# A change to a kernel

A Trainium2 kernel in raw Bass. Each change is traced through the code before it is run; then its result is given, and at the end why.

## The inputs

From the reference program:

~~~python
D_MODEL = 1024
BATCH = 1
SEQ = 2048
DEPTH = 1
DEC_BATCH = 1
DEC_SEQ = 64
PAST_LEN = 1024
CHUNK = 64
N_BRANCH = 4
W_BR = D_MODEL // 2
GMLP_CHUNK = 128
GMLP_HEADS = 4
GMLP_HD = W_BR // GMLP_HEADS
CONV_K = 31
POOL_WINDOWS = (2, 4, 8, 16)
POOL_GROUPS = len(POOL_WINDOWS)
POOL_GD = W_BR // POOL_GROUPS
POOL_STATE = max(POOL_WINDOWS) - 1
SHORT_K = 3
N_PARTS = 12
N_IN = N_PARTS * W_BR + N_BRANCH * D_MODEL
SPLITS = tuple(W_BR * i for i in range(1, N_PARTS + 1))
EPS = 1e-6
kernel_name = 'hybrid_gated_branch_streaming_step'
_drawn_inputs = setup_inputs
def setup_inputs(seed: int = 0) -> dict:
    key = jax.random.key(seed)
    ks = jax.random.split(key, 22)
    n = jax.random.normal
    f32 = jnp.float32
    return {
        'x_prompt': n(ks[0], (BATCH, SEQ, D_MODEL), f32),
        'x_sample': n(ks[1], (DEC_BATCH, DEC_SEQ, D_MODEL), f32),
        'state_conformer_conv': 0.5 * n(ks[2], (DEPTH, DEC_BATCH, CONV_K - 1, W_BR), f32),
        'state_pool': n(ks[3], (DEPTH, DEC_BATCH, POOL_STATE, W_BR), f32),
        'state_short_conv': 0.5 * n(ks[4], (DEPTH, DEC_BATCH, SHORT_K - 1, W_BR), f32),
        'g_pre': 1.0 + 0.05 * n(ks[5], (DEPTH, D_MODEL), f32),
        'g_post': 1.0 + 0.05 * n(ks[6], (DEPTH, D_MODEL), f32),
        'w_in': n(ks[7], (DEPTH, D_MODEL, N_IN), f32) * D_MODEL ** -0.5,
        'b_gate': 0.02 * n(ks[8], (DEPTH, N_BRANCH * D_MODEL), f32),
        'ln_v_g': 1.0 + 0.05 * n(ks[9], (DEPTH, W_BR), f32),
        'ln_v_b': 0.02 * n(ks[10], (DEPTH, W_BR), f32),
        'w_s': n(ks[11], (DEPTH, GMLP_HEADS, GMLP_CHUNK, GMLP_CHUNK), f32) * GMLP_CHUNK ** -0.5,
        'b_s': 1.0 + 0.1 * n(ks[12], (DEPTH, GMLP_HEADS, GMLP_CHUNK), f32),
        'conv_b_w': n(ks[13], (DEPTH, CONV_K, W_BR), f32) * CONV_K ** -0.5,
        'conv_b_bias': 0.02 * n(ks[14], (DEPTH, W_BR), f32),
        'ln_b_g': 1.0 + 0.05 * n(ks[15], (DEPTH, W_BR), f32),
        'ln_b_b': 0.02 * n(ks[16], (DEPTH, W_BR), f32),
        'pool_w': n(ks[17], (DEPTH, POOL_GROUPS, POOL_GD, POOL_GD), f32) * POOL_GD ** -0.5,
        'pool_scale': 1.0 + 0.1 * n(ks[18], (DEPTH, W_BR), f32),
        'conv_d_w': n(ks[19], (DEPTH, SHORT_K, W_BR), f32) * SHORT_K ** -0.5,
        'w_branch': n(ks[20], (DEPTH, N_BRANCH, W_BR, D_MODEL), f32) * W_BR ** -0.5,
        'w_out': n(ks[21], (DEPTH, D_MODEL, D_MODEL), f32) * D_MODEL ** -0.5,
    }
def setup_inputs(seed=0):
    import zlib
    import numpy as np
    out = dict(_drawn_inputs(seed))
    spreads = {}
    factors = {'state_short_conv': 8.768,
     'b_gate': 8.0,
     'ln_v_b': 2.725,
     'conv_b_bias': 6.788,
     'ln_b_g': 3.954,
     'ln_b_b': 23.286,
     'state_pool': 3.302,
     'pool_scale': 3.015,
     'b_s': 3.374}
    for name, (base, spread) in spreads.items():
        noise = np.random.default_rng([zlib.crc32(name.encode()), seed]).standard_normal(out[name].shape)
        drawn = base * np.exp(spread * noise) if base else spread * noise
        out[name] = __import__('jax').numpy.asarray(drawn.astype(out[name].dtype))
    for name, factor in factors.items():
        out[name] = (out[name] * factor).astype(out[name].dtype)
    return out
~~~

## The kernel

This version passes the check below. Parts that the changes do not touch are left out, as marked.

~~~python
import concourse.bass as bass
from concourse import mybir
F32 = mybir.dt.float32
F32R = mybir.dt.float32r
ALU = mybir.AluOpType
ACT = mybir.ActivationFunctionType
P = 128
DM = 1024
WB = 512
SEQ = 2048
DEC = 64
KT = DM // P
CT = WB // P
CK = 31
CH = CK - 1
PH = 15
SH = 2
EPS = 1e-6
BLK = 512
NBLK = SEQ // BLK
# ... lines 21 to 28 stand in the diff
    UNIT0[_n], MAIN0[_n] = _u, _m
    _u += _c
    _m += _c // 2 if _n[0] == "G" else _c
UPB, MAIN = _u, _m
NU = UPB * NBLK
A_U, A_V, A_Z, B_A, B_B, B_Z, C_X, C_Z, D_B, D_C, D_X, D_Z = range(12)
BRANCHES = [2, 0, 3, 1]
OUTBUF = [0, 1, 0, 1]
COLS = {}
# ... lines 38 to 44 stand in the diff
def half_unit(u):
    r = u % UPB
    return any(n[0] == "G" and UNIT0[n] <= r < UNIT0[n] + c and (r - UNIT0[n]) % 2 for n, c in SECTIONS)
def unit_tiles(u):
    return CT if half_unit(u) else KT
def side_jobs():
# ... lines 51 to 56 stand in the diff
                        ("H", 0 if last else 2)]:
            first[name, j + (name == "H")] = k
# ... lines 59 to 61 left out
SIDE = side_jobs()
def build(nc, x_t, w_main, w_branch, cols, rows, bs_rows, ws_t, mask_t, pool_w, ident_in,
# ... lines 64 to 66 left out
    def sb(name, shape, dt=F32, addr=None):
        n = 4
        for s in shape[1:]:
            n *= s
        if addr is None:
            addr = at[0]
            at[0] += (n + 31) // 32 * 32
        return nc.alloc_sbuf_tensor_at(name, list(shape), dt, offset=addr).ap()
    at[0] = (nc.sbuf_base + 31) // 32 * 32
    h_hi, h_lo = sb("h_hi", [P, KT, WMAX], F32R), sb("h_lo", [P, KT, WMAX], F32R)
# ... lines 77 to 83 left out
    cb = sb("cb", [P, CT, WMAX])
# ... lines 85 to 87 left out
    EL = PH + BLK + PH + DEC + 2
# ... lines 89 to 91 left out
    vT = sb("vT", [P, CT, WMAX], addr=a)
    a += CT * WMAX * 4
    win_a = sb("win_a", [P, EL], addr=a)
    pooled = [sb(f"pooled{b}", [P, WMAX], addr=a + EL * 4 + b * WMAX * 4) for b in range(2)]
    a = at[0]
    xr = sb("xr", [P, KT, WMAX])
    cpy = [sb(f"cpy{b}", [P, WMAX], addr=a + b * WMAX * 4) for b in range(2)]
# ... lines 99 to 104 stand in the diff
    sq_y = sb("sq_y", [P, WMAX], addr=a + EL * 4)
    tmp = sb("tmp", [P, WMAX])
    diag = sb("diag", [P, BLK // P + 1, P])
    ones = sb("ones", [P, P])
    mean_dm = sb("mean_dm", [P, 2])
    lnv_g_bc, lnv_b_bc = sb("lnv_g_bc", [P, WB]), sb("lnv_b_bc", [P, WB])
    bs_bc = sb("bs_bc", [P, CT, P])
    ws = sb("ws", [P, CT, P])
    poolw = sb("poolw", [P, CT, P])
    ident = sb("ident", [P, P])
    mean_mat = sb("mean_mat", [P, P])
# ... lines 116 to 124 left out
    acc = nc.alloc_psum_tensor("acc", [P, 2, 2, 512], F32).ap()
    side = nc.alloc_psum_tensor("side", [P, 2, 1024], F32).ap()
# ... lines 127 to 132 left out
    acc_free = [sem(f"acc_free{s}") for s in range(2)]
    side_done, side_free = sem("side_done"), sem("side_free")
    z_sig_ready, sig_used = sem("z_sig_ready"), sem("sig_used")
    cpy_used, ext_used = sem("cpy_used"), sem("ext_used")
    vn_ready, pooled_ready, sums_ready = sem("vn_ready"), sem("pooled_ready"), sem("sums_ready")
# ... lines 138 to 145 left out
    states_ready, states_stored, v_stored = sem("states_ready"), sem("states_stored"), sem("v_stored")
# ... lines 147 to 154 left out
    def accv(s, j):
        if j == NBLK - 1:
            return acc[:, s, :, 0:WMAX // 2]
        return acc[:, s, 0, :]
    def tv(ap, j):
        if j == NBLK - 1:
            return ap[:, 0:WMAX].rearrange("p (a b) -> p a b", a=2)
        return ap[:, 0:BLK]
# ... lines 163 to 167 left out
        for t0, n, c0 in segments(j, hist):
# ... lines 169 to 173 left out
    def side_pieces(j):
        return [(0, BLK), (BLK, DEC)] if j == NBLK - 1 else [(0, BLK)]
    def c1(name, i=0):
        return col[:, bass.ds(COLS[name] + i, 1)]
    def f(ap):
        return ap.bitcast(F32)
    TPB = BLK // P
# ... lines 181 to 183 left out
    def load_x(eng, j):
        for b in range(KT // 2):
            eng.dma_start(xr[:, 2 * b:2 * b + 2, 0:width(j)],
                          x_t[:, 2 * b:2 * b + 2, j * BLK:j * BLK + width(j)]).then_inc(x_loaded[b], 16)
    def each(eng, start, end, body):
        if end - start == 1:
            body(start)
        else:
            with eng.Fori(start, end) as i:
                body(i)
# ... lines 194 to 196 left out
    def _(sp):
        def load(u, r, src, n):
            if not isinstance(u, int) or u >= RING:
                sp.wait_ge(w_lo_done, u - RING + 1)
            sp.dma_start(w_raw[r % RING][:, 0:n], src).then_inc(w_landed[r % RING], 16)
        load_x(sp, 0)
        for b in range(KT // 2 - 1):
            sp.wait_ge(x_loaded[b], 16)
        for j in range(NBLK):
# ... lines 206 to 212 stand in the diff
                            if r % 2 == 0:
# ... lines 214 to 220 stand in the diff
                    def body(i):
                        for r in range(4):
                            src = w_main[bass.ds(MAIN0[name] + i * 4 + r, 1), :, :].rearrange("o p n -> (o p) n")
                            load(u0 + i * 4 + r, r, src, DM)
# ... lines 225 to 230 left out
    def _(pool):
        def lo(u, r, n, first=False):
# ... lines 233 to 236 left out
        def tick(u, r, like):
            if not isinstance(u, int) or u + AHEAD < NU:
                lo(u + AHEAD, r + AHEAD, unit_tiles(like + AHEAD) * P)
        powers = [0]
        def power(n, rows=P):
            powers[0] += 1
            pool.wait_ge(msq_ready, powers[0])
            pool.tensor_tensor(rstd[0:rows, 0:n], msq[0:rows, 0:n], nhalf[0:rows, 0:n],
                               ALU.pow).then_inc(rstd_ready, 1)
# ... lines 246 to 262 left out
        for j in range(NBLK):
            last = j == NBLK - 1
            for name, count in SECTIONS:
                u0 = j * UPB + UNIT0[name]
                def body(i, like=0):
# ... lines 268 to 295 stand in the diff
            pool.wait_ge(y_scaled, m // 2 + 1)
            pool.tensor_tensor(xr[:, m, :], xr[:, m, :], yT[:, m, :], ALU.add).then_inc(y_odd_ready, 1)
    @blk.scalar
    def _(act):
        def hi(u, r, n, first=False):
            s = r % RING
            act.wait_ge(w_landed[s], (u // RING + 1) * 16 if isinstance(u, int) else u)
            act.activation(w_hi[s][:, 0:n], w_raw[s][:, 0:n], ACT.Copy).then_inc(w_hi_done, 1)
        def tick(u, r, like):
            if isinstance(u, int) and u + AHEAD >= NU:
                return
            s = (r + AHEAD) % RING
            n = unit_tiles(like + AHEAD) * P
            if not isinstance(u, int) or u >= 1:
                act.wait_ge(acc_done, u)
            act.wait_ge(w_landed[s], (u - r) * (16 // RING) + ((r + AHEAD) // RING + 1) * 16)
            act.activation(w_hi[s][:, 0:n], w_raw[s][:, 0:n], ACT.Copy).then_inc(w_hi_done, 1)
        def done(u):
            act.wait_ge(acc_done, u + 1)
        def sigmoid(j, u, r, q, par, ready, bias=0.0):
            done(u)
# ... lines 317 to 322 stand in the diff
            a, b = Y_GROUPS[g]
            act.wait_ge(y_ready, j * KT + b)
            act.dma_start(y_t[:, a:b, j * BLK:j * BLK + width(j)], xr[:, a:b, 0:width(j)]).then_inc(y_stored, 16)
        def h_part(j, k):
            act.wait_ge(xs_ready, j * KT + k + 1)
            w = width(j)
            act.activation(h_hi[:, k, 0:w], xr[:, k, 0:w], ACT.Copy).then_inc(h_hi_done, 1)
        for dst, src in [(ident[:, :], ident_in), (col[:, :], cols)]:
# ... lines 331 to 338 left out
        for dst, src in [(bs_bc[:, :, :], bs_rows.partition_broadcast(P)),
                         (ws[:, :, :], ws_t), (tmp[:, 0:P], mask_t), (poolw[:, :, :], pool_w),
                         (smp_g[:, :, :], st_conv), (smp_c[:, :, :], st_pool), (smp_d[:, :, :], st_short),
                         (lnv_g_bc[:, :], rows[0:WB].partition_broadcast(P)),
                         (lnv_b_bc[:, :], rows[WB:2 * WB].partition_broadcast(P))]:
# ... lines 344 to 349 left out
        for j in range(NBLK):
# ... lines 351 to 371 left out
            u0 = ub + UNIT0["C"]
            for r in range(8):
# ... lines 374 to 376 left out
                if r % 4 < 2:
# ... lines 378 to 380 left out
                    pcs = pieces(j, PH)
                    for n, (t0, m, c0, b, a0) in enumerate(pcs):
# ... lines 383 to 389 stand in the diff
                c = r // 2
                tick(u, r, u)
                if r % 2 == 0:
                    done(u)
                    if j * 8 + c >= 2:
# ... lines 395 to 416 stand in the diff
                    u = u0 + i * 4 + r
                    tick(u, r, u0 + like * 4 + r)
                    if r == 0:
                        done(u)
# ... lines 421 to 442 stand in the diff
                tick(u, r, u)
                done(u)
                act.wait_ge(sig_used, q0 + 56 + r - 1)
                act.activation(tv(sig[r % 2], j), accv(r % 2, j), ACT.Square).then_inc(sq_ready, 1)
                act.activation(tv(yT[:, r, :], j), accv(r % 2, j), ACT.Copy,
                               scale=c1("g_post", r)).then_inc(acc_free[r % 2], 1)
# ... lines 449 to 460 left out
        for dst, src in [(conv_p, halo_g), (pool_p, halo_c), (short_p, halo_d),
                         (conv_s, smp_g), (pool_s, smp_c), (short_s, smp_d)]:
# ... lines 463 to 466 left out
    def _(dve):
# ... lines 468 to 495 left out
        def ready_at(s, half):
            dve.wait_ge(acc_free[s], half + 1)
# ... lines 498 to 507 left out
        def conv_step(j, t):
            dve.drain()
            for c in range(CT):
                for t0, n, c0 in segments(j, CH):
                    src = glu[:, c, bass.ds(c0 - CH + t, n)]
                    dst = cb[:, c, t0:t0 + n]
                    if isinstance(t, int) and t == 0:
                        dve.tensor_scalar(dst, src, c1("conv_w", c * CK), c1("conv_bias", c), ALU.mult, ALU.add)
                    else:
                        dve.scalar_tensor_tensor(dst, src, c1("conv_w", c * CK + t), dst, ALU.mult, ALU.add)
# ... lines 518 to 537 left out
        dve.drain().then_inc(side_free, 1)
        dve.wait_ge(const_loaded, 16 * 9)
# ... lines 540 to 545 stand in the diff
            w = width(j)
            dve.wait_ge(acc_done, ub + 2)
# ... lines 548 to 551 left out
            for c in range(CT):
# ... lines 553 to 555 left out
                for t0, m, c0, b, a0 in pieces(j, CH):
                    ins = dve.tensor_tensor(glu[:, c, c0:c0 + m], acc[:, 1, b, a0:a0 + m],
# ... lines 558 to 560 left out
                if j:
# ... lines 562 to 564 left out
                    else:
                        if c == 1:
                            dve.wait_ge(xres_loaded, 16 * j)
                            dve.wait_ge(side_done, k + 2)
                        for m in range(*Y_GROUPS[c - 1]):
                            y_chunk(j - 1, m, k + 1)
                        if c == 3:
                            dve.drain().then_inc(side_free, 1)
            dve.drain()
# ... lines 574 to 580 stand in the diff
            def v_tile(t):
                if t == TPB:
                    return side[0:DEC, (k + 2) % 2, 0:WB]
# ... lines 584 to 590 left out
            dve.tensor_scalar(msq[:, 0:TPB], mv[:, 0:TPB, 1], EPS, None, ALU.add).then_inc(msq_ready, 1)
# ... lines 592 to 594 left out
                dve.wait_ge(y_stored, 16 * len(Y_GROUPS) * j)
# ... lines 596 to 611 stand in the diff
                dve.drain()
                dve.bn_aggr(mv[0:DEC, TPB, :], stats[0:DEC, TPB, :])
                dve.drain()
                dve.tensor_scalar(msq[0:DEC, 0:1], mv[0:DEC, TPB, 1:2], EPS, None, ALU.add).then_inc(msq_ready, 1)
                msqs[0] += 1
# ... lines 617 to 623 stand in the diff
                length = BLK + PH + (PH + DEC if last else 0)
                ready_at(c % 2, (ub + UNIT0["C"]) // 2 + c // 2 * 2)
                src, bufs = e, [win_a, win_b]
                for s in range(c + 1):
# ... lines 628 to 632 left out
                    src = dst
# ... lines 634 to 650 left out
            for i in range(2):
# ... lines 652 to 656 left out
                    pool_chunk(c)
# ... lines 658 to 698 stand in the diff
                        half = i * 2 + (u0 // 2 + r)
                        ready_at(0, half)
                        dve.wait_ge(acc_done, i * 4 + (u0 + 2 * r + 2))
                        dst = merged[:, bass.ds(m, 1), 0:w].rearrange("p o w -> p (o w)")
                        if ph == 0:
                            dve.tensor_tensor(tv(dst, j), accv(1, j), tv(sig[r], j),
                                              ALU.mult).then_inc(acc_free[1], 1)
                            dve.drain().then_inc(sig_used, 1)
                        else:
                            dve.tensor_tensor(tv(tmp, j), accv(1, j), tv(sig[r], j),
                                              ALU.mult).then_inc(acc_free[1], 1)
                            dve.drain().then_inc(sig_used, 1)
                            dve.tensor_tensor(dst, dst, tmp[:, 0:w], ALU.add)
                            if ph == 3:
                                dve.drain()
                                split_merged(m)
                        if ph == 2 and not last:
                            if r == 0:
                                dve.wait_ge(x_loaded[i], 16 * (j + 2))
                            dve.drain()
                            dve.tensor_tensor(tmp[:, 0:wn], xr[:, m, 0:wn], xr[:, m, 0:wn], ALU.mult)
                            dve.drain()
                            add_square(sq_x, tmp, wn, m == 0)
# ... lines 722 to 729 stand in the diff
                    for i in range(start, end):
                        body(i)
                else:
                    each(dve, start, end, body)
            def split_merged(m):
                b, c = m // CT, m % CT
                src, hi, lo = merged[:, m, 0:w], merged_hi[b][:, c, 0:w], merged_lo[b][:, c, 0:w]
# ... lines 737 to 743 stand in the diff
                dve.tensor_copy(e[:, 0:SH], halo_d[:, i, :])
                if last:
                    dve.tensor_copy(e[:, SH + BLK:2 * SH + BLK], smp_d[:, i, :])
                half = u // 2 + 2 * i
                ready_at(0, half)
                dve.wait_ge(acc_done, u + 4 * i + 2)
                for t0, m, c0, b, a0 in pieces(j, SH):
                    ins = dve.tensor_tensor(e[:, c0:c0 + m], acc[:, 1, b, a0:a0 + m], cpy[par][:, t0:t0 + m],
# ... lines 752 to 754 left out
                for tap in range(3):
                    for t0, m, c0 in segments(j, SH):
                        src, dst = e[:, c0 - SH + tap:c0 - SH + tap + m], tmp[:, t0:t0 + m]
                        if tap == 0:
                            dve.tensor_scalar(dst, src, c1("short_w", i * 3), None, ALU.mult)
                        else:
                            dve.scalar_tensor_tensor(dst, src, c1("short_w", i * 3 + tap), dst, ALU.mult, ALU.add)
                    dve.drain()
# ... lines 763 to 805 stand in the diff
                                  ALU.mult).then_inc(ln_ready, 1)
            dve.drain().then_inc(side_free, 1)
            for c in range(CT):
                u = ub + UNIT0["Z"] + c
                dve.wait_ge(lnsig_ready, j * CT + c + 1)
                dve.tensor_scalar(cb[:, c, 0:w], cb[:, c, 0:w], c1("ln_g", c), c1("ln_b", c), ALU.mult, ALU.add)
                dve.drain()
# ... lines 813 to 825 stand in the diff
            if not last:
                rstd_rows(j + 1, SIDE["H", j + 1])
            merge(3, 1, 2)
            if not last:
                dve.wait_ge(side_done, SIDE["H", j + 1] + 2)
# ... lines 831 to 851 left out
    def _(pe):
        def run_unit(j, u, half, r, rhs_hi, rhs_lo, nk, per_k=None):
            s, slot = r % 2, r % RING
            if not isinstance(half, int) or half >= 1:
                pe.wait_ge(acc_free[s], half)
            pe.wait_ge(w_lo_done, u + 1)
            for k in range(nk):
                if per_k:
                    per_k(k)
                wk = slice(k * P, (k + 1) * P)
                for n, (wt, mv_) in enumerate([(w_hi, rhs_hi), (w_hi, rhs_lo), (w_lo, rhs_hi)]):
                    for b, (t0, m) in enumerate(tiles(j)):
                        ins = pe.matmul(acc[:, s, b, 0:m], wt[slot][:, wk], mv_[:, k, t0:t0 + m],
                                        start=(k == 0 and n == 0), stop=(k == nk - 1 and n == 2))
            ins.then_inc(acc_done, 1)
        def section(j, name, start, end, body):
            u0 = j * UPB + UNIT0[name]
            if j == 0 and name == "B":
                for i in range(start, end):
                    body(i, u0 + 4 * i, u0 // 2 + 2 * i)
            else:
                each(pe, start, end, lambda i: body(i, i * 4 + u0, i * 2 + u0 // 2))
        def full(j):
            return lambda i, u, half, r: run_unit(j, u + r, half + r // 2, r, h_hi, h_lo, KT)
        def slot_free(k):
            if not isinstance(k, int) or k >= 2:
                pe.wait_ge(side_free, k - 1)
        def sum_job(j, k, src, mean):
            slot_free(k)
            for t in range(n_tok(j)):
                n = rows_of(t)
                ins = pe.matmul(side[0:n, k % 2, t:t + 1], src[:, t * P:t * P + n], mean, start=True, stop=True)
            ins.then_inc(side_done, 1)
# ... lines 885 to 908 left out
        for j in range(NBLK):
            last = j == NBLK - 1
            w = width(j)
            ub = j * UPB
            for r in range(8):
# ... lines 914 to 918 left out
                if j and r == 3:
# ... lines 920 to 961 stand in the diff
                for t in range(n_tok(j)):
                    n = rows_of(t)
# ... lines 964 to 970 stand in the diff
                    for r in (0, 2):
                        run_unit(j, u + r, half + r // 2, r, h_hi, h_lo, KT)
# ... lines 973 to 984 stand in the diff
                for r in range(4):
# ... lines 986 to 1000 stand in the diff
            gated(3, 1, 2)
# ... lines 1002 to 1006 left out
            for m in range(KT):
# ... lines 1008 to 1011 left out
                for k in range(KT):
                    if m == 0:
                        pe.wait_ge(merge_ready, j * KT + k + 1)
                    for n, (wt, parts) in enumerate([(w_hi, merged_hi), (w_hi, merged_lo), (w_lo, merged_hi)]):
                        for b, (t0, mm) in enumerate(tiles(j)):
                            ins = pe.matmul(acc[:, s, b, 0:mm], wt[slot][:, k * P:(k + 1) * P],
# ... lines 1018 to 1026 left out
def kernel(x_prompt, x_sample, state_conformer_conv, state_pool, state_short_conv, g_pre, g_post, w_in,
# ... lines 1028 to 1034 left out
        return w[:, c0:c0 + P].reshape(k, P, P).transpose(1, 0, 2).reshape(P, k * P)
    w_in, w_br, w_o = (np.asarray(a)[0] for a in (w_in, w_branch, w_out))
# ... lines 1037 to 1043 stand in the diff
            main += [part(A_V, c) for c in range(CT)]
        elif name == "C":
# ... lines 1046 to 1050 left out
        elif name == "Z":
            main += [part(B_Z, c) for c in range(CT)]
# ... lines 1053 to 1065 stand in the diff
        "w_main": np.stack(main),
        "w_branch": np.stack([tiles_of(w_br[b], m * P) for b in BRANCHES for m in range(KT)]),
# ... lines 1068 to 1078 left out
    ins, args = {}, []
    for name, a in arrays.items():
        a = np.ascontiguousarray(a)
        ins[f"in_{name}"] = a
        args.append(nc.dram_tensor(f"in_{name}", a.shape, mybir.dt.from_np(a.dtype), kind="ExternalInput").ap())
    for name, shape in _OUTS:
        args.append(nc.dram_tensor(f"out_{name}", shape, F32, kind="ExternalOutput").ap())
# ... lines 1086 to 1094 left out
~~~

## The check

Each version is built for the chip and then run in the instruction-level simulator with its race detector on. The run must end, and the outputs must be finite and agree with the reference within bounds. A version can fail by a data race, a semaphore race, a deadlock, NaN or inf, wrong values, a read of memory that it has not written, or a refusal by the build. The simulator fills memory that was never written with NaN and refuses most reads of bytes that still belong to an earlier tile. The race detector takes semaphore waits and drains, with what follows from them, as order. Queue order serves between TensorE's matmuls and transposes, except in the row-tile case below; on another engine it does not order a compute instruction's write after an earlier compute instruction's read, whatever the distance. It also counts as data races, when nothing orders them, two engines on one PSUM bank and 32-partition quadrant, reads included; two matmuls from different row tiles of one tiling mode into one bank and quadrant; and two Pool instructions in which different Q7 cores both read or both write the same 16 partitions, the cores being counted from each operand's start partition. A wait on an engine's compute instruction covers its earlier compute instructions. Most reads of SBUF or PSUM bytes last written under another tensor's name are refused, padding included.

## Change 1, to the kernel above

~~~diff
--- before.py
+++ after.py
@@ -21,8 +21,9 @@
 WMAX = BLK + DEC
 RING = 4
 AHEAD = RING - 1
-SECTIONS = [("B", 8), ("V", 4), ("C", 8), ("M", 8), ("G0", 16), ("D", 16), ("G1", 16), ("Z", 4),
-            ("G2", 16), ("G3", 16), ("O", 8)]
+SECTIONS = [("B", 8), ("V", 4), ("C", 8), ("M", 8), ("G0", 16), ("D", 16), ("G1", 16),
+            ("G2", 12), ("Z", 4), ("G2b", 4), ("G3", 16), ("O", 8)]
+GATED = {"G0": (0, 0), "G1": (1, 0), "G2": (2, 0), "G2b": (2, 6), "G3": (3, 0)}
 UNIT0, MAIN0 = {}, {}
 _u = _m = 0
 for _n, _c in SECTIONS:
@@ -38,7 +39,7 @@
 _o = 0
 for _n, _c in [("b_gate", 4 * KT), ("conv_w", CT * CK), ("conv_bias", CT), ("ln_g", CT), ("ln_b", CT),
                ("pool_scale", CT), ("short_w", CT * 3), ("g_pre", KT), ("g_post", KT),
-                ("inv_count", 16)]:
+                ("inv_count", 16), ("lnv_g", CT), ("lnv_b", CT)]:
     COLS[_n] = _o
     _o += _c
 NCOLS = _o
@@ -51,6 +52,8 @@
     first, k = {}, 0
     first["H", 0] = k
     k += 2
+    first["K", 0] = k
+    k += 1
     for j in range(NBLK):
         last = j == NBLK - 1
         for name, n in [("Y", 2 if j else 0), ("V", 3 if last else 2), ("P", CT), ("M", CT), ("L", 3),
@@ -99,6 +102,7 @@
     win_b = sb("win_b", [P, EL], addr=a + 2 * WMAX * 4)
     v_n = sb("v_n", [P, BLK // P + 1, WB], addr=a + KT * WMAX * 4 - (BLK // P + 1) * WB * 4)
     sig = [sb(f"sig{b}", [P, WMAX]) for b in range(2)]
+    zc = [sb(f"zc{b}", [P, WMAX]) for b in range(2)]
     a = at[0]
     ext = [sb(f"ext{b}", [P, EL]) for b in range(2)]
     sq_x = sb("sq_x", [P, WMAX], addr=a)
@@ -206,7 +210,7 @@
             for name, count in SECTIONS:
                 u0 = j * UPB + UNIT0[name]
                 if name[0] == "G":
-                    ph = int(name[1])
+                    ph, m0 = GATED[name]
                     def body(i):
                         for r in range(4):
                             m = i * 2 + r // 2
@@ -214,7 +218,7 @@
                                 src = w_main[bass.ds(MAIN0[name] + m, 1), :, :].rearrange("o p n -> (o p) n")
                                 load(u0 + i * 4 + r, r, src, DM)
                             else:
-                                src = w_branch[bass.ds(ph * KT + m, 1), :, :].rearrange("o p n -> (o p) n")
+                                src = w_branch[bass.ds(ph * KT + m0 + m, 1), :, :].rearrange("o p n -> (o p) n")
                                 load(u0 + i * 4 + r, r, src, WB)
                     each(sp, 0, count // 4, body)
                 else:
@@ -268,28 +272,32 @@
                     for r in range(4):
                         tick(u0 + i * 4 + r, r, u0 + like * 4 + r)
                 n = count // 4
-                if name in ("B", "O"):
+                if name in ("B", "C", "O"):
                     for r in range(count):
                         tick(u0 + r, r, u0 + r)
                         if name == "B" and j and r == 1:
                             power(TPB + 1)
+                        if name == "C" and r == 1:
+                            power(n=TPB)
+                        if name == "C" and r == 3 and last:
+                            power(1, DEC)
                         if name == "O" and not last:
                             h_part(j + 1, r)
                 elif n == 1:
                     body(0)
+                elif name == "G2":
+                    each(pool, 0, n - 1, body)
+                    for r in range(4):
+                        tick(u0 + 4 * n - 4 + r, r, u0 + 4 * n - 4 + r)
+                        if r == 1:
+                            power(TPB + 1)
                 else:
                     first = int(name == "G3" and not last)
                     if first:
                         body(0)
                         power(TPB + 1)
                     each(pool, first, n - 1, body)
-                    if name == "G1":
-                        power(TPB + 1)
                     body(n - 1, n - 1)
-                if name == "V":
-                    power(n=TPB)
-                    if last:
-                        power(1, DEC)
         power(TPB + 1)
         pool.wait_ge(xres_loaded, 16 * NBLK)
         for m in range(1, KT, 2):
@@ -317,6 +325,9 @@
             if not isinstance(q, int) or q >= 2:
                 act.wait_ge(sig_used, q - 1)
             act.activation(tv(sig[par], j), accv(r % 2, j), ACT.Sigmoid, bias=bias).then_inc(ready, 1)
+        def sigmoid_and_copy(j, u, r, q, par, bias=0.0):
+            sigmoid(j, u, r, q, par, z_sig_ready, bias)
+            act.activation(tv(zc[par], j), accv(r % 2, j), ACT.Copy).then_inc(acc_free[r % 2], 1)
         def load_xres(j):
             act.dma_start(xr[:, :, 0:width(j)], x_t[:, :, j * BLK:j * BLK + width(j)]).then_inc(xres_loaded, 16)
         def store_y(j, g):
@@ -383,7 +394,7 @@
                         ins = act.activation(ext[c % 2][:, c0:c0 + m], acc[:, r % 2, b, a0:a0 + m], ACT.Copy)
                     ins.then_inc(acc_free[r % 2], 1)
                 else:
-                    sigmoid(j, u, r, q0 + 4 + c, c % 2, z_sig_ready)
+                    sigmoid_and_copy(j, u, r, q0 + 4 + c, c % 2)
             u0 = ub + UNIT0["M"]
             for r in range(8):
                 u = u0 + r
@@ -395,22 +406,24 @@
                         act.wait_ge(cpy_used, j * 8 + c - 1)
                     act.activation(tv(cpy[c % 2], j), accv(0, j), ACT.Copy).then_inc(acc_free[0], 1)
                 else:
-                    sigmoid(j, u, r, q0 + 8 + c, c % 2, z_sig_ready)
+                    sigmoid_and_copy(j, u, r, q0 + 8 + c, c % 2)
                 if last and r == 1:
                     act.wait_ge(vn_ready, j + 1)
-                    act.dma_start(v_s, v_n[0:DEC, TPB, :]).then_inc(v_stored, 16)
-            def gates(ph, qg):
-                u0 = ub + UNIT0[f"G{ph}"]
+                    act.dma_start(v_s, lnv_g_bc[0:DEC, :]).then_inc(v_stored, 16)
+            def gates(name, qg):
+                u0, n = ub + UNIT0[name], dict(SECTIONS)[name] // 4
+                ph, m0 = GATED[name]
                 def body(i, like=0):
                     for r in range(4):
                         tick(u0 + i * 4 + r, r, u0 + like * 4 + r)
                         if r % 2 == 0:
                             m = i * 2 + r // 2
                             sigmoid(j, u0 + i * 4 + r, r, q0 + qg + m, (r // 2) % 2, acc_free[0],
-                                    c1("b_gate", BRANCHES[ph] * KT + m))
-                each(act, 0, 3, body)
-                body(3, 3)
-            gates(0, 12)
+                                    c1("b_gate", BRANCHES[ph] * KT + m0 + m))
+                if n > 1:
+                    each(act, 0, n - 1, body)
+                body(n - 1, n - 1)
+            gates("G0", 12)
             u0 = ub + UNIT0["D"]
             def body_d(i, par, like):
                 for r in range(4):
@@ -421,22 +434,27 @@
                         act.wait_ge(cpy_used, i + (j * 8 + 4 - 1))
                         act.activation(tv(cpy[par], j), accv(0, j), ACT.Copy).then_inc(acc_free[0], 1)
                     if r == 3:
-                        sigmoid(j, u, r, q0 + 20 + i, par, z_sig_ready)
+                        sigmoid_and_copy(j, u, r, q0 + 20 + i, par)
             for i in range(4):
                 body_d(i, i % 2, i)
-            gates(1, 24)
+            if not last:
+                act.wait_ge(cpy_used, j * 8 + 8)
+                load_x(act, j + 1)
+            gates("G1", 24)
+            gates("G2", 32)
             u0 = ub + UNIT0["Z"]
             for r in range(4):
                 tick(u0 + r, r, u0 + r)
                 act.wait_ge(ln_ready, j * CT + r + 1)
-                act.wait_ge(sig_used, q0 + 32 + 2 * r - 1)
+                act.wait_ge(sig_used, q0 + 38 + 2 * r - 1)
                 act.activation(sig[0][:, 0:width(j)], cb[:, r, 0:width(j)], ACT.Sigmoid,
                                bias=c1("ln_b", r), scale=c1("ln_g", r)).then_inc(lnsig_ready, 1)
-                sigmoid(j, u0 + r, r, q0 + 32 + 2 * r + 1, 1, z_sig_ready)
-            if not last:
-                load_x(act, j + 1)
-            gates(2, 40)
-            gates(3, 48)
+                done(u0 + r)
+                act.wait_ge(sig_used, q0 + 38 + 2 * r)
+                act.activation(tv(sig[1], j), accv(r % 2, j), ACT.Sigmoid).then_inc(z_sig_ready, 1)
+                act.activation(tv(zc[1], j), accv(r % 2, j), ACT.Copy).then_inc(acc_free[r % 2], 1)
+            gates("G2b", 46)
+            gates("G3", 48)
             u0 = ub + UNIT0["O"]
             for r in range(8):
                 u = u0 + r
@@ -540,6 +558,12 @@
         dve.tensor_tensor(ws[:, :, :], ws[:, :, :], tmp[:, 0:P].unsqueeze(1).to_broadcast([P, CT, P]), ALU.mult)
         dve.wait_ge(halo_zeroed, 1)
         dve.drain().then_inc(const_ready, 1)
+        k = SIDE["K", 0]
+        dve.wait_ge(side_done, k + 1)
+        for c in range(CT):
+            dve.scalar_tensor_tensor(bs_bc[:, c, :], side[:, k % 2, c * P:(c + 1) * P], c1("lnv_b", c),
+                                     bs_bc[:, c, :], ALU.mult, ALU.add)
+        dve.drain().then_inc(side_free, 1)
         for j in range(NBLK):
             last = j == NBLK - 1
             ub = j * UPB
@@ -574,7 +598,7 @@
             dve.tensor_copy(halo_g[:, :, :], glu[:, :, BLK:BLK + CH])
             if last:
                 dve.tensor_copy(smp_g[:, :, :], glu[:, :, CH + BLK + DEC:2 * CH + BLK + DEC])
-            for t in range(3):
+            for t in range(4):
                 conv_step(j, t)
             k = SIDE["V", j]
             dve.wait_ge(side_done, k + 2)
@@ -596,16 +620,10 @@
             def v_norm(t, n, r):
                 dve.tensor_scalar(v_n[0:n, t, :], v_tile(t), mv[0:n, t, 0:1], rstd[0:n, r:r + 1],
                                   ALU.subtract, ALU.mult)
-            def v_affine(t, n):
-                dve.tensor_tensor(v_n[0:n, t, :], v_n[0:n, t, :], lnv_g_bc[0:n, :], ALU.mult)
-                dve.drain()
-                dve.tensor_tensor(v_n[0:n, t, :], v_n[0:n, t, :], lnv_b_bc[0:n, :], ALU.add)
             for t in range(TPB):
                 v_norm(t, P, t)
                 if t % 2:
                     dve.drain().then_inc(side_free, 1)
-            for t in range(TPB):
-                v_affine(t, P)
             if last:
                 dve.wait_ge(side_done, k + 3)
                 dve.bn_stats(stats[0:DEC, TPB, :], v_tile(TPB))
@@ -617,7 +635,9 @@
                 dve.wait_ge(rstd_ready, msqs[0])
                 v_norm(TPB, DEC, 0)
                 dve.drain().then_inc(side_free, 1)
-                v_affine(TPB, DEC)
+                dve.tensor_tensor(lnv_g_bc[0:DEC, :], v_n[0:DEC, TPB, :], lnv_g_bc[0:DEC, :], ALU.mult)
+                dve.drain()
+                dve.tensor_tensor(lnv_g_bc[0:DEC, :], lnv_g_bc[0:DEC, :], lnv_b_bc[0:DEC, :], ALU.add)
             dve.drain().then_inc(vn_ready, 1)
             def pool_chunk(c):
                 e = ext[c % 2]
@@ -658,41 +678,45 @@
                 for c in (2 * i, 2 * i + 1):
                     u = ub + UNIT0["C"] + 4 * i + 2 + c % 2
                     dve.wait_ge(z_sig_ready, j * 16 + c + 1)
-                    dve.tensor_tensor(tv(sig[c % 2], j), accv(u % 2, j), tv(sig[c % 2], j),
-                                      ALU.mult).then_inc(acc_free[u % 2], 1)
+                    ready_at(u % 2, u // 2)
                     k = SIDE["P", j] + c
                     dve.wait_ge(side_done, k + 1)
                     dve.drain()
                     dve.scalar_tensor_tensor(tmp[:, 0:w], side[:, k % 2, 0:w], c1("pool_scale", c),
                                              sig[c % 2][:, 0:w], ALU.mult, ALU.mult)
                     dve.drain().then_inc(side_free, 1)
+                    dve.tensor_tensor(tmp[:, 0:w], tmp[:, 0:w], zc[c % 2][:, 0:w], ALU.mult)
+                    dve.drain()
                     result(j, 0, c, before=sig_used)
-                    conv_step(j, 3 + c)
             for c in range(CT):
                 u = ub + UNIT0["M"] + 2 * c
                 k = SIDE["M", j] + c
                 dve.wait_ge(side_done, k + 1)
                 dve.drain()
-                dve.tensor_tensor(tmp[:, 0:BLK].rearrange("p (a t) -> p a t", t=P),
-                                  side[:, k % 2, 0:BLK].rearrange("p (a t) -> p a t", t=P),
-                                  bs_bc[:, c, :].unsqueeze(1).to_broadcast([P, TPB, P]), ALU.add)
+                dve.scalar_tensor_tensor(tmp[:, 0:BLK].rearrange("p (a t) -> p a t", t=P),
+                                         side[:, k % 2, 0:BLK].rearrange("p (a t) -> p a t", t=P), c1("lnv_g", c),
+                                         bs_bc[:, c, :].unsqueeze(1).to_broadcast([P, TPB, P]), ALU.mult, ALU.add)
                 if last:
-                    dve.tensor_tensor(tmp[:, BLK:WMAX], side[:, k % 2, BLK:WMAX], bs_bc[:, c, 0:DEC], ALU.add)
+                    dve.scalar_tensor_tensor(tmp[:, BLK:WMAX], side[:, k % 2, BLK:WMAX], c1("lnv_g", c),
+                                             bs_bc[:, c, 0:DEC], ALU.mult, ALU.add)
                 dve.drain().then_inc(side_free, 1)
                 ready_at(0, u // 2)
                 dve.tensor_tensor(tmp[:, 0:w], tmp[:, 0:w], cpy[c % 2][:, 0:w], ALU.mult)
                 dve.drain().then_inc(cpy_used, 1)
                 dve.wait_ge(z_sig_ready, j * 16 + 4 + c + 1)
-                dve.tensor_tensor(tv(sig[c % 2], j), accv(1, j), tv(sig[c % 2], j),
-                                  ALU.mult).then_inc(acc_free[1], 1)
-                dve.drain()
+                ready_at(1, u // 2)
                 dve.tensor_tensor(tmp[:, 0:w], tmp[:, 0:w], sig[c % 2][:, 0:w], ALU.mult)
+                dve.drain()
+                dve.tensor_tensor(tmp[:, 0:w], tmp[:, 0:w], zc[c % 2][:, 0:w], ALU.mult)
                 dve.drain().then_inc(sig_used, 1)
                 result(j, 1, c)
-                conv_step(j, 7 + c)
+                if c % 2:
+                    conv_step(j, 4 + c // 2)
             wn = width(min(j + 1, NBLK - 1))
-            def merge(ph, start, end, with_conv=False):
+            def merge(ph, start, end, conv_at=None):
                 u0 = ub + UNIT0[f"G{ph}"]
+                if ph == 2 and start == 3:
+                    u0 = ub + UNIT0["G2b"] - 12
                 def body(i):
                     for r in range(2):
                         m = i * 2 + r
@@ -722,8 +746,8 @@
                         if ph == 3 and not last and i >= 2:
                             for k in (2 * (m - CT), 2 * (m - CT) + 1):
                                 x_scaled(j + 1, k, SIDE["H", j + 1] + 1)
-                        if with_conv:
-                            conv_step(j, m + 11)
+                        if conv_at is not None:
+                            conv_step(j, m + conv_at)
                         dve.drain()
                 dve.drain()
                 if ph >= 2:
@@ -737,7 +761,7 @@
                 dve.tensor_copy(hi, src)
                 dve.drain()
                 dve.tensor_tensor(lo, src, f(hi), ALU.subtract).then_inc(merge_ready, 1)
-            merge(0, 0, 4, with_conv=True)
+            merge(0, 0, 4, conv_at=6)
             def body_d(i, par):
                 u = ub + UNIT0["D"]
                 e = ext[0]
@@ -763,43 +787,45 @@
                 dve.tensor_copy(halo_d[:, i, :], e[:, BLK:BLK + SH])
                 if last:
                     dve.tensor_copy(smp_d[:, i, :], e[:, SH + BLK + DEC:2 * SH + BLK + DEC])
-                conv_step(j, 19 + 3 * i)
                 dve.wait_ge(acc_done, u + 4 * i + 3)
                 dve.tensor_tensor(tv(tmp, j), accv(0, j), tv(tmp, j), ALU.mult).then_inc(acc_free[0], 1)
-                conv_step(j, 20 + 3 * i)
+                conv_step(j, 14 + 2 * i)
                 dve.wait_ge(z_sig_ready, j * 16 + 8 + i + 1)
-                dve.tensor_tensor(tv(sig[par], j), accv(1, j), tv(sig[par], j),
-                                  ALU.mult).then_inc(acc_free[1], 1)
+                ready_at(1, half + 1)
                 dve.drain()
                 dve.tensor_tensor(tmp[:, 0:w], tmp[:, 0:w], sig[par][:, 0:w], ALU.mult)
+                dve.drain()
+                dve.tensor_tensor(tmp[:, 0:w], tmp[:, 0:w], zc[par][:, 0:w], ALU.mult)
                 dve.drain().then_inc(sig_used, 1)
                 result(j, 0, i)
-                conv_step(j, 21 + 3 * i)
+                conv_step(j, 15 + 2 * i)
             for i in range(CT):
                 body_d(i, i % 2)
+            merge(1, 0, 4, conv_at=22)
+            conv_step(j, 30)
             dve.drain()
-            dve.tensor_tensor(win_b[:, 0:w], cb[:, 0, 0:w], cb[:, 1, 0:w], ALU.add)
+            dve.tensor_tensor(sq_y[:, 0:w], cb[:, 0, 0:w], cb[:, 1, 0:w], ALU.add)
             for c in (2, 3):
                 dve.drain()
-                ins = dve.tensor_tensor(win_b[:, 0:w], win_b[:, 0:w], cb[:, c, 0:w], ALU.add)
+                ins = dve.tensor_tensor(sq_y[:, 0:w], sq_y[:, 0:w], cb[:, c, 0:w], ALU.add)
             ins.then_inc(sums_ready, 1)
-            merge(1, 0, 1)
+            merge(2, 0, 1)
             k = SIDE["L", j]
             dve.wait_ge(side_done, k + 1)
             for c in range(CT):
                 dve.tensor_tensor(cb[:, c, 0:w], cb[:, c, 0:w], side[:, k % 2, 0:w], ALU.subtract)
             dve.drain().then_inc(side_free, 1)
-            dve.tensor_tensor(win_b[:, 0:w], cb[:, 0, 0:w], cb[:, 0, 0:w], ALU.mult)
+            dve.tensor_tensor(sq_y[:, 0:w], cb[:, 0, 0:w], cb[:, 0, 0:w], ALU.mult)
             for c in (1, 2, 3):
                 dve.tensor_tensor(tmp[:, 0:w], cb[:, c, 0:w], cb[:, c, 0:w], ALU.mult)
                 dve.drain()
-                ins = dve.tensor_tensor(win_b[:, 0:w], win_b[:, 0:w], tmp[:, 0:w], ALU.add)
+                ins = dve.tensor_tensor(sq_y[:, 0:w], sq_y[:, 0:w], tmp[:, 0:w], ALU.add)
                 if c < 3:
                     dve.drain()
             ins.then_inc(sums_ready, 1)
-            merge(1, 1, 3)
+            merge(2, 1, 2)
             rstd_rows(j, k + 1)
-            merge(1, 3, 4)
+            merge(2, 2, 3)
             dve.wait_ge(side_done, k + 3)
             for c in range(CT):
                 dve.tensor_tensor(cb[:, c, 0:w], cb[:, c, 0:w], side[:, (k + 2) % 2, 0:w],
@@ -813,13 +839,14 @@
                 dve.tensor_tensor(tmp[:, 0:w], cb[:, c, 0:w], sig[0][:, 0:w], ALU.mult)
                 dve.drain().then_inc(sig_used, 1)
                 dve.wait_ge(z_sig_ready, j * 16 + 12 + c + 1)
-                dve.tensor_tensor(tv(sig[1], j), accv(u % 2, j), tv(sig[1], j), ALU.mult).then_inc(acc_free[u % 2], 1)
-                dve.drain()
+                ready_at(u % 2, u // 2)
                 dve.tensor_tensor(tmp[:, 0:w], tmp[:, 0:w], sig[1][:, 0:w], ALU.mult)
+                dve.drain()
+                dve.tensor_tensor(tmp[:, 0:w], tmp[:, 0:w], zc[1][:, 0:w], ALU.mult)
                 dve.drain().then_inc(sig_used, 1)
                 result(j, 1, c)
             dve.drain()
-            merge(2, 0, 4)
+            merge(2, 3, 4)
             if not last:
                 dve.drain().then_inc(sumsq_ready, 1)
             merge(3, 0, 1)
@@ -920,42 +947,40 @@
                     row_job(j - 1, SIDE["Y", j] + 1)
             if j == 0:
                 pe.wait_ge(const_ready, 1)
-            u = ub + UNIT0["V"]
+                k = SIDE["K", 0]
+                slot_free(k)
+                pe.matmul(side[:, k % 2, 0:CT * P], ones[:, :], ws[:, :, :].rearrange("p c t -> p (c t)"),
+                          start=True, stop=True).then_inc(side_done, 1)
+            uv = ub + UNIT0["V"]
             for r in range(4):
-                run_unit(j, u + r, (u + r) // 2, r, h_hi, h_lo, KT)
-            k = SIDE["V", j]
-            slot_free(k + 1)
-            for c in range(CT):
-                pe.wait_ge(acc_free[c % 2], (u + c) // 2 + 1)
-                for t in range(TPB):
-                    s = (k + t // 2) % 2
-                    ins = pe.transpose(side[:, s, t % 2 * 512 + c * P:t % 2 * 512 + (c + 1) * P],
-                                       vT[:, c, t * P:(t + 1) * P], ident[:, :])
-                    if c == CT - 1 and t % 2:
-                        ins.then_inc(side_done, 1)
-            for i in range(2):
-                for r in range(4):
-                    u = ub + UNIT0["C"] + 4 * i + r
-                    run_unit(j, u, u // 2, r, h_hi, h_lo, KT)
-                    if last and i == 0 and r == 0:
-                        k = SIDE["V", j] + 2
-                        slot_free(k)
-                        for c in range(CT):
-                            ins = pe.transpose(side[0:DEC, k % 2, c * P:(c + 1) * P], vT[:, c, BLK:WMAX],
-                                               ident[:, :])
-                        ins.then_inc(side_done, 1)
-                    if r >= 2:
-                        c = 2 * i + r - 2
-                        k = SIDE["P", j] + c
-                        slot_free(k)
-                        pe.wait_ge(pooled_ready, j * CT + c + 1)
-                        for t0, m in side_pieces(j):
-                            ins = pe.matmul(side[:, k % 2, t0:t0 + m], poolw[:, c, :], pooled[c % 2][:, t0:t0 + m],
-                                            start=True, stop=True)
-                        ins.then_inc(side_done, 1)
-            for c in range(CT):
-                u = ub + UNIT0["M"] + 2 * c
-                run_unit(j, u, u // 2, u % RING, h_hi, h_lo, KT)
+                run_unit(j, uv + r, (uv + r) // 2, r, h_hi, h_lo, KT)
+            def v_job():
+                k = SIDE["V", j]
+                slot_free(k + 1)
+                for c in range(CT):
+                    pe.wait_ge(acc_free[c % 2], (uv + c) // 2 + 1)
+                    for t in range(TPB):
+                        s = (k + t // 2) % 2
+                        ins = pe.transpose(side[:, s, t % 2 * 512 + c * P:t % 2 * 512 + (c + 1) * P],
+                                           vT[:, c, t * P:(t + 1) * P], ident[:, :])
+                        if c == CT - 1 and t % 2:
+                            ins.then_inc(side_done, 1)
+            def v_sample_job():
+                k = SIDE["V", j] + 2
+                slot_free(k)
+                for c in range(CT):
+                    ins = pe.transpose(side[0:DEC, k % 2, c * P:(c + 1) * P], vT[:, c, BLK:WMAX],
+                                       ident[:, :])
+                ins.then_inc(side_done, 1)
+            def p_job(c):
+                k = SIDE["P", j] + c
+                slot_free(k)
+                pe.wait_ge(pooled_ready, j * CT + c + 1)
+                for t0, m in side_pieces(j):
+                    ins = pe.matmul(side[:, k % 2, t0:t0 + m], poolw[:, c, :], pooled[c % 2][:, t0:t0 + m],
+                                    start=True, stop=True)
+                ins.then_inc(side_done, 1)
+            def m_job(c):
                 k = SIDE["M", j] + c
                 slot_free(k)
                 pe.wait_ge(vn_ready, j + 1)
@@ -964,7 +989,23 @@
                     ins = pe.matmul(side[:, k % 2, t * P:t * P + n], v_n[0:n, t, c * P:(c + 1) * P],
                                     ws[0:n, c, 0:n], start=True, stop=True)
                 ins.then_inc(side_done, 1)
-                run_unit(j, u + 1, u // 2, (u + 1) % RING, h_hi, h_lo, KT)
+            for r in range(8):
+                u = ub + UNIT0["C"] + r
+                run_unit(j, u, u // 2, r, h_hi, h_lo, KT)
+                if r == 0:
+                    v_job()
+                if r == 2 and last:
+                    v_sample_job()
+                if r in (4, 5):
+                    p_job(r - 4)
+            for r in range(8):
+                u = ub + UNIT0["M"] + r
+                run_unit(j, u, u // 2, u % RING, h_hi, h_lo, KT)
+                if r < 2:
+                    p_job(2 + r)
+                if r in (2, 4, 6):
+                    m_job(r // 2 - 1)
+            m_job(3)
             def gated(ph, start, end):
                 b = OUTBUF[ph]
                 def body(i, u, half):
@@ -973,12 +1014,15 @@
                         run_unit(j, u + r + 1, half + r // 2, r + 1, out_hi[b], out_lo[b], CT)
                 if start == 0:
                     pe.wait_ge(res_ready, 16 * j + 4 * ph + 4)
-                section(j, f"G{ph}", start, end, body)
+                if ph == 2 and start == 3:
+                    body(0, ub + UNIT0["G2b"], (ub + UNIT0["G2b"]) // 2)
+                else:
+                    section(j, f"G{ph}", start, end, body)
             def l_job(k, n):
                 slot_free(k)
                 pe.wait_ge(sums_ready, n)
                 for t0, m in side_pieces(j):
-                    ins = pe.matmul(side[:, k % 2, t0:t0 + m], mean_mat[:, :], win_b[:, t0:t0 + m],
+                    ins = pe.matmul(side[:, k % 2, t0:t0 + m], mean_mat[:, :], sq_y[:, t0:t0 + m],
                                     start=True, stop=True)
                 ins.then_inc(side_done, 1)
             def body4(i, u, half):
@@ -986,15 +1030,16 @@
                     run_unit(j, u + r, half + r // 2, r, h_hi, h_lo, KT)
             gated(0, 0, 4)
             section(j, "D", 0, 4, body4)
-            gated(1, 0, 1)
+            gated(1, 0, 4)
+            gated(2, 0, 1)
             l_job(SIDE["L", j], 2 * j + 1)
-            gated(1, 1, 3)
+            gated(2, 1, 2)
             pe.wait_ge(sums_ready, 2 * j + 2)
-            sum_job(j, SIDE["L", j] + 1, win_b, mean_mat[:, 0:1])
-            gated(1, 3, 4)
+            sum_job(j, SIDE["L", j] + 1, sq_y, mean_mat[:, 0:1])
+            gated(2, 2, 3)
             row_job(j, SIDE["L", j] + 2)
             section(j, "Z", 0, 1, body4)
-            gated(2, 0, 4)
+            gated(2, 3, 4)
             gated(3, 0, 1)
             if not last:
                 square_job(j + 1, SIDE["H", j + 1], sq_x)
@@ -1037,7 +1082,7 @@
     part = lambda p, c: tiles_of(w_in, p * WB + c * P)
     gate = lambda b, m: tiles_of(w_in, 12 * WB + b * DM + m * P)
     main = []
-    for name, _ in SECTIONS:
+    for name, n in SECTIONS:
         if name == "B":
             main += [part(p, c) for c in range(CT) for p in (B_B, B_A)]
         elif name == "V":
@@ -1053,13 +1098,14 @@
         elif name == "O":
             main += [tiles_of(w_o, m * P) for m in range(KT)]
         else:
-            main += [gate(BRANCHES[int(name[1])], m) for m in range(KT)]
+            ph, m0 = GATED[name]
+            main += [gate(BRANCHES[ph], m0 + m) for m in range(n // 2)]
     chan = lambda a: np.asarray(a).reshape(-1, P).T
     taps = lambda a: np.asarray(a)[0].reshape(-1, CT, P).transpose(2, 1, 0)
     inv_count = np.broadcast_to(1.0 / np.arange(1, 17, dtype=np.float32), (P, 16))
     cols = np.concatenate([chan(b_gate), taps(conv_b_w).reshape(P, -1), chan(conv_b_bias), chan(ln_b_g),
                            chan(ln_b_b), chan(pool_scale), taps(conv_d_w).reshape(P, -1), chan(g_pre),
-                           chan(g_post), inv_count], axis=1)
+                           chan(g_post), inv_count, chan(ln_v_g), chan(ln_v_b)], axis=1)
     arrays = {
         "x_t": np.concatenate([np.asarray(x_prompt)[0], np.asarray(x_sample)[0]]).T.reshape(KT, P, -1)
                  .transpose(1, 0, 2),
~~~

### Trace

1. Hunks in order.
 - SECTIONS splits G2 into 12 + 4 units around Z; GATED gives (ph, m0).
 - COLS gains lnv_g and lnv_b.
 - SIDE gains job K, one index after H of block 0.
 - SBUF gains zc (2 × [P, WMAX]).
 - SP and the host packing use m0.
 - Pool moves the V powers into C and the L power into G2.
 - ACT copies z into zc and frees acc there; `load_x` moves before G1; Z and G2b follow G2; v_s is stored from lnv_g_bc.
 - DVE, before the block loop, waits for K and folds lnv_b into bs_bc; v_affine goes; conv steps are respread; the sums move from win_b to sq_y.
 - PE issues K after block 0's B section, and the V, P and M jobs move later.

2. Sections and counts. B 8, V 4, C 8, M 8, G0 16, D 16, G1 16, G2 12, Z 4, G2b 4, G3 16, O 8 give UPB = 120, the same sum as before. Every section starts at a multiple of 4, so ring slots and acc parity stay aligned. `GATED["G2b"] = (2, 6)` with count 4 gives m = 6, 7, and MAIN0 gains n // 2 = 2 entries for it. The host packs `gate(BRANCHES[ph], m0 + m) for m in range(n // 2)`: 6 for G2, 2 for G2b. SP's branch index is `ph * KT + m0 + m`. These agree.

3. Side numbering. `first["H", 0]` = 0, k becomes 2, `first["K", 0]` = 2, then k = 3. For j = 0, Y has 0 jobs, so V starts at 3. K's slot is 2 % 2 = 0, and its output side[:, 0, 0:512] is 2 KiB of fp32, one bank. Operand shapes: ones [P, P] against ws [P, 512]; legal for a matmul.

4. Value of K. ones.T @ ws sums the masked weights over the source position on every partition. DVE then does `bs_bc[:, c, :] = side * lnv_b + bs_bc`, with lnv_b a per-channel column. The M result becomes lnv_g times the product plus this, which is the affine moved past the matmul. Arithmetic is consistent, and only one PSUM tensor input is used. The in-place write of bs_bc is elementwise.

5. When can K run? DVE's order before the loop is:
 - `dve.drain().then_inc(const_ready, 1)`
 - `dve.wait_ge(side_done, k + 1)`, that is side_done ≥ 3
 - the four bs_bc operations, then side_free
 - only then `for j in range(NBLK)`.
 PE's order for j = 0 is `for r in range(8):` over the B units, and after that loop, at the outer indentation, `if j == 0: pe.wait_ge(const_ready, 1)` and the K matmul. So K follows all eight B units. Question: can PE finish those eight while DVE has not entered its loop?

6. Run the B units by hand. The host packs B as `for p in (B_B, B_A)` for each c, and `run_unit` takes `s, slot = r % 2, r % RING`, so even r (B_B) goes to acc slot 0 and odd r (B_A) to acc slot 1. `run_unit` has `if not isinstance(half, int) or half >= 1: pe.wait_ge(acc_free[s], half)`.
 - r = 0: half 0, no wait; acc[0]; acc_done 1.
 - r = 1: half 0, no wait; acc[1]; acc_done 2.
 - r = 2: half 1, waits acc_free[0] ≥ 1.
 - r = 3: half 1, s = 1, waits acc_free[1] ≥ 1.
 The calling lines in B (914 to 918) are left out, but all other callers pass u // 2, and the slots cannot be reused safely otherwise.

7. Who can raise acc_free[1] the first time? The printed consumer of the odd B units is DVE: `ins = dve.tensor_tensor(glu[:, c, c0:c0 + m], acc[:, 1, b, a0:a0 + m], ...`, inside the block loop, after `dve.wait_ge(acc_done, ub + 2)`. Its increment stands among left-out lines 558 to 560, directly after `ins`. ACT's new slot-1 copies (`sigmoid_and_copy`) belong to C, M, D and Z, all later. So acc_free[1] stays 0 until DVE enters the loop.

8. The even side gives no way round. ACT's sigmoid waits `act.wait_ge(sig_used, q - 1)` once q ≥ 2, and sig_used is raised by DVE as it consumes sig. Even if r = 2 runs, r = 3 is blocked by step 7.

9. Could side_done reach 3 without K? The jobs ahead are H's two, giving side_done = 2. Y has none for j = 0, and V comes after K on PE. Nothing else printed before the loop raises side_done. The cycle is therefore: DVE waits for side_done 3 from K; K is behind B unit 3 in PE's program; unit 3 waits for acc_free[1] ≥ 1; that comes from DVE's glu behind its own wait. Each engine's stream runs in program order at its waits, so no schedule escapes. The Trainium skill's hang page lists an unsatisfiable set of semaphore waits as a cause of exactly this.

10. Was it closed before? Previously DVE only raised const_ready before the loop and PE only waited on it after B, a one-way dependency. The added reply from PE to DVE makes the cycle.

11. sq_y and earlier loads. sq_y lies at a + EL * 4 = a + 2432 bytes, over ext[1]; body_d uses `e = ext[0]`, so D does not clash, and ext[1]'s pool reader is done by then. Moving the sums off win_b takes them out of xr, which `load_x(act, j + 1)` now fills before G1. That load waits for `cpy_used ≥ j * 8 + 8`, eight cpy uses per block (M 4, D 4). v_n's last readers, the M matmuls, precede the DVE reads of M that stand before these increments. Closed.

12. zc reuse. ACT writes zc[par] after `sigmoid` has waited for sig_used, and DVE raises sig_used only after the drain that follows its zc product; in Z, `act.wait_ge(sig_used, q0 + 38 + 2 * r)` covers the preceding use. In P, `result(..., before=sig_used)` carries the increment in left-out lines. Counts: G2 takes q 32 to 37, Z 38 to 45, G2b 46 and 47, G3 48 on. They join up.

13. lnv_g_bc is overwritten on rows 0:DEC in the last block only, after which no printed line uses it as a scale; the v_s store waits for vn_ready. No fault. zc adds 4608 bytes per partition; the total cannot be formed from the printed lines.

14. Weighing: the cycle of step 9 is met in block 0, is certain on every schedule, and precedes any new read in the later sections. The forecast is that DVE stops at its wait for K, PE stops at the fourth B unit, and the run deadlocks.

Verdict before the run: it deadlocks (chance of passing: 4 in 100).

### Result

The version deadlocked.

~~~text
DeadlockException: Deadlock detected!
simulate(): machine quiescent with 21 timeline(s) still parked — deadlock:
  core 0 I-10336: parked on SemWait { wait: SyncWait { sync_type: semaphore, id: 112, ant_name: Some("acc_free1"), wait_mode: sem_ge_imm, wait_value: Some(1), wait_reg: None }, receive_overhead_ns: 12 }
  core 0 I-142: parked on SemWait { wait: SyncWait { sync_type: semaphore, id: 105, ant_name: Some("w_lo_done"), wait_mode: sem_ge_imm, wait_value: Some(8), wait_reg: None }, receive_overhead_ns: 0 }
  core 0 I-1993: parked on SemWait { wait: SyncWait { sync_type: semaphore, id: 104, ant_name: Some("w_hi_done"), wait_mode: sem_ge_imm, wait_value: Some(8), wait_reg: None }, receive_overhead_ns: 35 }
[cut]
~~~

## Trying a fix

Step 9 found it: `acc_free1` at 1 in the message is PE's fourth B unit; `w_lo_done` and `w_hi_done` at 8 are weight streams stalled behind it. The rest is cut. DVE's wait for K must follow its B reads; in-loop folding keeps PE's order.

~~~diff
--- before.py
+++ after.py
@@ -559,10 +559,4 @@
         dve.wait_ge(halo_zeroed, 1)
         dve.drain().then_inc(const_ready, 1)
-        k = SIDE["K", 0]
-        dve.wait_ge(side_done, k + 1)
-        for c in range(CT):
-            dve.scalar_tensor_tensor(bs_bc[:, c, :], side[:, k % 2, c * P:(c + 1) * P], c1("lnv_b", c),
-                                     bs_bc[:, c, :], ALU.mult, ALU.add)
-        dve.drain().then_inc(side_free, 1)
         for j in range(NBLK):
             last = j == NBLK - 1
@@ -601,4 +595,11 @@
             for t in range(4):
                 conv_step(j, t)
+            if j == 0:
+                k = SIDE["K", 0]
+                dve.wait_ge(side_done, k + 1)
+                for c in range(CT):
+                    dve.scalar_tensor_tensor(bs_bc[:, c, :], side[:, k % 2, c * P:(c + 1) * P], c1("lnv_b", c),
+                                             bs_bc[:, c, :], ALU.mult, ALU.add)
+                dve.drain().then_inc(side_free, 1)
             k = SIDE["V", j]
             dve.wait_ge(side_done, k + 2)
~~~

DVE now frees B's accumulators before it waits for K, so PE finishes B and issues K. The fold still precedes V's side jobs, keeping `side_free` in numbered order: V's `slot_free(4)` asks for 3, from H's two and K. `bs_bc` is first used in M, after drains. The remaining risk is a fault that the early stop hid, such as a lost drain where `conv_step` left the pool loop, whose chunk code is not printed. Passing is more likely than not. Chance of passing: 70 in 100.

The patched version passed the check.

The pass confirms the cure in the simulator; the patched version was not run on a chip. The fold, K and its order on PE all stay. The printed part of the message does not show DVE's wait for K; the patch moves only that wait and the fold behind it, so its pass bears out that half of the cycle.

"must follow its B reads" holds only with K left after B on PE, and there only for the first three of the four reads, since by the inferred half argument the last odd unit waits for `acc_free[1]` at 3. On the printed lines, K ahead of B was another place to mend. "DVE now frees B's accumulators" likely fits odd units only. The origin of the `w_hi_done` wait rests on left-out lines.

## Why change 1 failed

The deciding rule is that a wait placed ahead of a loop must not need work that the producer issues only after output of that loop. That an unsatisfiable set of semaphore waits hangs comes from the Trainium skill's page on debugging hangs. Before the change, `const_ready` ran one way, from DVE to PE, and nothing before DVE's block loop waited for a job behind B. A chip would hang too (not run).

The trace in hindsight. The forecast was right, and by the true cause. Steps 5, 6, 7 and 9 decided it, and they hold on the point that matters.

One detail of step 7 is false: Z does not call `sigmoid_and_copy`, because its copy into `zc[1]` is written out in the Z loop. Z still comes after B, so the argument stands.

Step 6 inferred the half argument of the left-out B caller; the printed wait value bears it out for the parked unit, though the message names no engine. Step 7 placed the `then_inc` among left-out lines, and step 8 leaned on unprinted ACT code for B. The pass of the patched version settles, for the simulator, the left-out lines that step 12 leaned on and the SBUF total that step 13 left open.

To carry over. When a one-time job is added whose producer engine and consumer engine already hand work to each other, place its wait in both programs and check that the consumer issues, ahead of its wait, everything that the producer needs in order to reach that job.
